# A change to a kernel

A Trainium2 kernel in Tile. Each change is traced through the code before it is run; then its result is given, and at the end why.

## The inputs

From the reference program:

~~~python
D_MODEL = 1024
BATCH = 1
SEQ = 512
DEPTH = 2
GRID_W = 64
CTX_LEN = 256
N_MIXERS = 2
N_ATTN_LAYERS = (DEPTH + 1) // 2
N_SSM_LAYERS = DEPTH // 2
EPS = 1e-6
HEAD_DIM = 64
N_HEADS = D_MODEL // HEAD_DIM
N_KV_HEADS = N_HEADS // 4
Q_PER_KV = N_HEADS // N_KV_HEADS
Q_DIM = N_HEADS * HEAD_DIM
QKV_DIM = (N_HEADS + 2 * N_KV_HEADS) * HEAD_DIM
WINDOW = 128
BLOCK = 128
ROPE_FREQS = HEAD_DIM // 4
ROPE_BASE = 10000.0
D_INNER = 2 * D_MODEL
SSM_HEAD_DIM = 64
SSM_HEADS = D_INNER // SSM_HEAD_DIM
SSM_GROUPS = 8
HEADS_PER_GROUP = SSM_HEADS // SSM_GROUPS
D_STATE = 128
D_CONV = 3
CHUNK = 128
CONV_DIM = D_INNER + 2 * SSM_GROUPS * D_STATE
IN_PROJ_DIM = D_INNER + CONV_DIM + 2 * SSM_HEADS
D_FF = ((8 * D_MODEL // 3 + 255) // 256) * 256
kernel_name = "hybrid_swa_ssd_diffusion_trunk"
F32 = jnp.float32
_drawn_inputs = setup_inputs
def setup_inputs(seed: int = 0) -> dict:
    key = jax.random.key(seed)
    ks = jax.random.split(key, 24)
    nrm = lambda k, shape, s: jax.random.normal(k, shape, F32) * s
    dt_init = jnp.exp(jax.random.uniform(ks[16], (N_SSM_LAYERS, 2, SSM_HEADS), F32,
                                         minval=math.log(1e-3), maxval=math.log(1e-1)))
    return {
        "x": nrm(ks[0], (BATCH, SEQ, D_MODEL), 1.0),
        "c": nrm(ks[1], (BATCH, D_MODEL), 1.0),
        "ctx": nrm(ks[2], (BATCH, CTX_LEN, D_MODEL), 1.0),
        "c_ctx": nrm(ks[3], (D_MODEL,), 1.0),
        "ada_w": nrm(ks[4], (DEPTH, D_MODEL, 6 * D_MODEL), 0.5 * D_MODEL ** -0.5),
        "ada_b": nrm(ks[5], (DEPTH, 6 * D_MODEL), 0.01),
        "norm_mix_g": 1.0 + nrm(ks[6], (DEPTH, D_MODEL), 0.05),
        "norm_ffn_g": 1.0 + nrm(ks[7], (DEPTH, D_MODEL), 0.05),
        "attn_w_qkv": nrm(ks[8], (N_ATTN_LAYERS, D_MODEL, QKV_DIM), D_MODEL ** -0.5),
        "attn_w_o": nrm(ks[9], (N_ATTN_LAYERS, Q_DIM, D_MODEL), Q_DIM ** -0.5),
        "attn_sinks": nrm(ks[10], (N_ATTN_LAYERS, N_HEADS), 1.0),
        "ssm_w_in": nrm(ks[11], (N_SSM_LAYERS, D_MODEL, IN_PROJ_DIM), D_MODEL ** -0.5),
        "ssm_conv_w": nrm(ks[12], (N_SSM_LAYERS, D_CONV, CONV_DIM), D_CONV ** -0.5),
        "ssm_conv_b": nrm(ks[13], (N_SSM_LAYERS, CONV_DIM), 0.01),
        "ssm_dt_bias": dt_init + jnp.log(-jnp.expm1(-dt_init)),
        "ssm_A_log": jnp.log(jax.random.uniform(ks[14], (N_SSM_LAYERS, 2, SSM_HEADS), F32, minval=1.0, maxval=16.0)),
        "ssm_D": 1.0 + nrm(ks[15], (N_SSM_LAYERS, SSM_HEADS), 0.1),
        "ssm_norm_g": 1.0 + nrm(ks[17], (N_SSM_LAYERS, D_INNER), 0.05),
        "ssm_w_out": nrm(ks[18], (N_SSM_LAYERS, D_INNER, D_MODEL), D_INNER ** -0.5),
        "ffn_w_gate": nrm(ks[19], (DEPTH, D_MODEL, D_FF), D_MODEL ** -0.5),
        "ffn_w_up": nrm(ks[20], (DEPTH, D_MODEL, D_FF), D_MODEL ** -0.5),
        "ffn_w_down": nrm(ks[21], (DEPTH, D_FF, D_MODEL), D_FF ** -0.5),
        "final_norm_g": 1.0 + nrm(ks[22], (D_MODEL,), 0.05),
    }
def setup_inputs(seed=0):
    import zlib
    import numpy as np
    out = dict(_drawn_inputs(seed))
    spreads = {}
    factors = {'ada_b': 3.406,
     'norm_mix_g': 2.797,
     'attn_sinks': 64.0,
     'ssm_conv_b': 8.0,
     'ssm_D': 44.944,
     'ssm_norm_g': 3.928}
    for name, (base, spread) in spreads.items():
        noise = np.random.default_rng([zlib.crc32(name.encode()), seed]).standard_normal(out[name].shape)
        drawn = base * np.exp(spread * noise) if base else spread * noise
        out[name] = __import__('jax').numpy.asarray(drawn.astype(out[name].dtype))
    for name, factor in factors.items():
        out[name] = (out[name] * factor).astype(out[name].dtype)
    return out
~~~

## The kernel

This version passes the check below. Parts that the changes do not touch are left out, as marked.

~~~python
from contextlib import ExitStack
import numpy as np
import concourse.bass as bass
import concourse.tile as tile
from concourse import mybir
from concourse._compat import with_exitstack
F32 = mybir.dt.float32
F32R = mybir.dt.float32r
AF = mybir.ActivationFunctionType
ALU = mybir.AluOpType
AX = mybir.AxisListType
PSUM = bass.MemoryType.PSUM
P = 128
D = 1024
KT = D // P
L = 512
NL = L // P
C = 256
NC_ = C // P
NT = NL + NC_
# ... lines 21 to 25 left out
G = 8
def shape_consts():
# ... lines 28 to 37 left out
    row, col = np.floor(pos / 64).astype(np.float32), (pos % 64).astype(np.float32)
    inv = (np.float32(10000.0) ** (-np.arange(16, dtype=np.float32) / np.float32(16))).astype(np.float32)
    ang = np.stack([row, col], axis=-1)[:, :, None].astype(np.float32) * inv
# ... lines 41 to 45 left out
class Weights:
# ... lines 47 to 60 left out
    def split(self, ap, gain=None, eng=None):
        nc = self.nc
        t = self.load(ap)
        n = ap.shape[1] * ap.shape[2]
        self.at += self.at % 2
        hi, lo = self.slot(), self.slot()
        if gain is None:
            nc.scalar.copy(out=hi[:, :n], in_=t[:, :n])
            (eng or nc.vector).tensor_tensor(out=lo[:, :n], in0=t[:, :n], in1=hi[:, :n].bitcast(F32), op=ALU.subtract)
        else:
            m = n // ap.shape[1]
            for i in range(ap.shape[1]):
                sl = slice(i * m, (i + 1) * m)
                g = gain[:, i:i + 1]
                nc.scalar.activation(out=hi[:, sl], in_=t[:, sl], func=AF.Copy, scale=g)
                nc.vector.scalar_tensor_tensor(out=lo[:, sl], in0=t[:, sl], scalar=g, in1=hi[:, sl].bitcast(F32),
                                               op0=ALU.mult, op1=ALU.subtract)
        return hi, lo
    def strassen(self, pairs, order, eng):
# ... lines 80 to 84 left out
        def put(i, j, src):
            hi, lo = f[i, j]
            nc.scalar.copy(out=hi, in_=src)
            nc.vector.tensor_tensor(out=lo, in0=src, in1=hi.bitcast(F32), op=ALU.subtract)
# ... lines 89 to 105 left out
def kernel_body(ctx: ExitStack, tc: tile.TileContext, x, c, ctx_in, c_ctx, ada_w, ada_b,
# ... lines 107 to 110 left out
    xs = [x[0, t * P:(t + 1) * P, :] for t in range(NL)] + [ctx_in[0, t * P:(t + 1) * P, :] for t in range(NC_)]
# ... lines 112 to 123 left out
        nc.tensor.matmul(ps, lhsT=ah, rhs=bh, start=start, stop=False)
        nc.tensor.matmul(ps, lhsT=ah, rhs=bl, start=False, stop=False)
        nc.tensor.matmul(ps, lhsT=al, rhs=bh, start=False, stop=stop)
# ... lines 127 to 140 left out
    pt = es_k.enter_context(tc.tile_pool(name="ptK", bufs=1, space=PSUM, reuse_waits="tile"))
    pk = es_k.enter_context(tc.tile_pool(name="pkA", bufs=6, space=PSUM, reuse_waits="tile"))
    with tc.tile_pool(name="init", bufs=1) as ip:
# ... lines 144 to 161 left out
        tp = pk.tile([P, 512], F32, tag="kv", name="tpA")
        nc.tensor.transpose(tp[:, 0:48], rowsA, ident[0:48, 0:48])
        nc.vector.tensor_copy(out=vecA, in_=tp[:, 0:48])
# ... lines 165 to 175 left out
    gates = {(i, j): dram.tile([2, D], F32, name=f"gate_{i}_{j}") for i in range(2) for j in (2, 5)}
    mod = {(i, j): cp.tile([P, 2, 8], F32, name=f"mod_{i}_{j}") for i in range(2) for j in range(6)}
    mod_gain = {(i, 1): gmix[i] for i in range(2)} | {(i, 4): gffn[i] for i in range(2)}
    def ada_steps(layer, ja, jb, ch, pp, slots=None):
        nm = f"{layer}_{ja}_{ch}"
        slots = slots or [(raw, "raw")]
        ps = pp.tile([P, 512], F32, tag="ada", name=f"ada_{nm}")
# ... lines 183 to 200 left out
        tp = ps
        for q in range(4):
            nc.tensor.transpose(tp[:, q * P:(q + 1) * P], sb[:, q * P:(q + 1) * P], ident)
        part = small.tile([P, 4, 2], F32, tag="adap", name=f"adap_{nm}")
        nc.vector.tensor_reduce(out=part, in_=tp.rearrange("p (q g s) -> p q s g", q=4, g=4)[:, :, 0:2, :], axis=AX.X, op=ALU.add)
# ... lines 206 to 222 left out
        for _ in ada_steps(*a):
            pass
    def rms(xt, junk, n, name):
        ss = small.tile([P, 1], F32, tag="ss", name=f"ss_{name}")
        nc.scalar.activation(out=junk, in_=xt, func=AF.Square, accum_out=ss)
# ... lines 228 to 236 left out
    def norm_steps(xt, v, layer, j, dst, name):
        xn = pools["nrm"].tile([P, D], F32, tag="xn", name=f"xn_{name}")
        r = rms(xt, xn, D, name)
        nc.vector.tensor_scalar(out=xn, in0=xt, scalar1=r, scalar2=None, op0=ALU.mult)
        yield
        for hf in range(2):
            ps = psum["c"].tile([P, 512], F32, name=f"ntr_{name}_{hf}")
# ... lines 244 to 262 left out
    def turn_oldest(keep=0):
        if len(lag) > keep:
            for _ in lag.pop(0):
                pass
    def on_pe():
        es = ExitStack()
        es.enter_context(tc.manual_schedule(engines={mybir.EngineType.PE}))
        return es
# ... lines 271 to 280 left out
        def tile(self, shape, dt, tag=None, name=None, bufs=None):
            return self.pool.tile(shape, dt, tag=self.tag, name=name, **self.kw)
    tr_ps = PP(pt, "t")
    def col_unit(w, kk, c0):
        return W.split(w[kk * 256:(kk + 1) * 256, c0:c0 + 512].rearrange("(k p) n -> p k n", p=P))
# ... lines 286 to 295 left out
    def load_x(t):
        xn[t] = early.tile([P, D], F32, name=f"xn0_{t}", bufs=1)
        nc.sync.dma_start(out=xn[t], in_=xs[t])
        sq = early.tile([P, D], F32, tag="sq", name=f"sq0_{t}", bufs=1)
        r = rms(xn[t], sq, D, f"l0_{t}")
        nc.vector.tensor_scalar(out=xn[t], in0=xn[t], scalar1=r, scalar2=None, op0=ALU.mult)
        hh[t] = hp.tile([P, KT, P], F32R, tag="hi", name=f"h0hi_{t}")
        hl[t] = hp.tile([P, KT, P], F32R, tag="lo", name=f"h0lo_{t}")
# ... lines 304 to 366 left out
    es_e.close()
# ... lines 368 to 373 left out
        ps = kvp[t]
# ... lines 375 to 381 left out
    def k_turn(t, pools):
        k0 = (t - NL) * P if t >= NL else C + t * P
        for i, dst in enumerate((kth, ktl)):
            tp = pools[i].tile([P, 512], F32R, tag="t", name=f"ktp_{t}_{i}")
            for g in range(4):
                nc.tensor.transpose(tp[:, g * P:(g + 1) * P], kk_of[t][:, i, g], identr)
            nc.scalar.copy(out=dst[:, :, k0:k0 + P], in_=tp.rearrange("p (g k) -> p g k", g=4).bitcast(F32))
# ... lines 389 to 396 left out
    def q_evac(w):
        t, b = work[w]
        ps = qps.pop(w)
# ... lines 400 to 404 left out
    def q_turn(w, i):
# ... lines 406 to 408 left out
        tp = pt.tile([P, 512], F32R, tag="t", name=f"qtp_{t}_{b}_{i}")
        for r in range(4):
            nc.tensor.transpose(tp[:, r * P:(r + 1) * P], qhl[w][:, 4 * i + r], identr)
        nc.scalar.copy(out=qT[t, b][:, 4 * i:4 * i + 4, :], in_=tp.rearrange("p (g k) -> p g k", g=4).bitcast(F32))
    qw = [col_units(w_qkv[0], 0), col_units(w_qkv[0], 512)]
    work = [(t, b) for t in (4, 5, 0, 1, 2, 3) for b in range(2)]
    es_m = on_pe()
# ... lines 416 to 430 left out
    es_k.close()
    pt = es_a.enter_context(tc.tile_pool(name="ptA", bufs=3, space=PSUM, reuse_waits="tile"))
    tr_ps = PP(pt, "t")
    pg = es_a.enter_context(tc.tile_pool(name="pgA", bufs=3, space=PSUM, reuse_waits="tile"))
    psS = es_a.enter_context(tc.tile_pool(name="psS", bufs=1, space=PSUM, reuse_waits="tile"))
# ... lines 436 to 439 left out
    def scores(t, b, h0, nh):
        q = qT[t, b]
        g = 2 * b + h0 // 4
        nm = f"{t}_{b}_{h0}"
        k_lo, k_hi = max(0, t - 1), min(NL - 1, t + 1)
        n = len(keys_of(t)) * P
        hd = slice(8 * b + h0, 8 * b + h0 + nh)
# ... lines 447 to 449 left out
        if t >= NL:
            S = psS.tile([P, 1024], F32, tag="S", name=f"S_{nm}")
            for r in range(nh):
                for i, kk in enumerate((kth, ktl)):
                    nc.tensor.matmul(S[:, r * C:(r + 1) * C], lhsT=q[:, h0 + r, :], rhs=kk[:, g, 0:C], start=i == 0, stop=i == 1)
            sv = S.rearrange("p (r n) -> p r n", r=nh)
            nc.vector.tensor_reduce(out=mx, in_=sv, axis=AX.X, op=ALU.max)
            nc.scalar.copy(out=pr[:, :, :n], in_=sv)
            yield
        for r in range(nh if t < NL else 0):
            S = psS.tile([P, 1024], F32, tag="S", name=f"S_{nm}_{r}")
            pv = pr[:, r, :n]
            for i, kk in enumerate((kth, ktl)):
                nc.tensor.matmul(S[:, 256:512], lhsT=q[:, h0 + r, :], rhs=kk[:, g, 0:C], start=i == 0, stop=i == 1)
                nc.tensor.matmul(S[:, 512:512 + n - C], lhsT=q[:, h0 + r, :],
                                 rhs=kk[:, g, C + k_lo * P:C + (k_hi + 1) * P], start=i == 0, stop=i == 1)
            sv = S[:, 256:256 + n]
# ... lines 467 to 476 left out
        soft[t, b, h0] = (pr, neg)
        yield
    def weights(t, b, h0, nh):
        pr, neg = soft[t, b, h0]
        nm = f"{t}_{b}_{h0}"
# ... lines 482 to 494 left out
    def values(t, b, h0, nh):
        pr, _ = soft.pop((t, b, h0))
        keys = keys_of(t)
        g = 2 * b + h0 // 4
        nm = f"{t}_{b}_{h0}"
        w = nh * P
        turned = []
        def turn(k0):
            kts = keys[k0:k0 + 4 // nh]
            m = w * len(kts)
            tp = pt.tile([P, 512], F32, tag="t", name=f"ptp_{nm}_{k0}")
            for a in range(len(kts)):
                for r in range(nh):
                    nc.tensor.transpose(tp[:, a * w + r * P:a * w + (r + 1) * P], pr[:, r, (k0 + a) * P:(k0 + a + 1) * P], ident)
            ph = late.tile([P, 512], F32, tag="ph", name=f"ph_{nm}_{k0}", bufs=3)
            evac(ph[:, :m], tp[:, :m])
            turned.append(ph)
        def use(k0):
            if b == 0 and h0 == 0 and k0 == 0:
                oh[t] = hp.tile([P, KT, P], F32R, tag="hi", name=f"ohi_{t}")
                ol[t] = hp.tile([P, KT, P], F32R, tag="lo", name=f"olo_{t}")
            if h0 % 4 == 0 and k0 == 0:
                po[t, g] = pg.tile([P, 512], F32, tag="g", name=f"po_{t}_{g}")
            dst = po[t, g][:, 64 * (h0 % 4):64 * (h0 % 4) + 64 * nh].rearrange("p (a q) -> p a q", q=P)
            ph = turned[k0 * nh // 4]
            for a, kt in enumerate(keys[k0:k0 + 4 // nh]):
                pv = ph[:, w * a:w * a + w].rearrange("p (a e q) -> p e a q", e=2, q=P)
                for e in range(2):
                    nc.tensor.matmul(dst[64 * e:64 * e + 64], lhsT=vt[kt][:, g, :], rhs=pv[:, e], start=k0 + a == 0,
                                     stop=k0 + a == len(keys) - 1)
            if k0 + 4 // nh >= len(keys) and (h0 + nh) % 4 == 0:
                pov = po.pop((t, g))[:, 0:2 * P].rearrange("p (a q) -> p a q", a=2)
# ... lines 527 to 530 left out
        return [lambda k0=k0: turn(k0) for k0 in ks], [lambda k0=k0: use(k0) for k0 in ks]
    seq, first_of = [], []
    for w, (t, b) in enumerate(work):
        nh = 2 if t < NL else 4
        first_of.append(len(seq))
        seq += [(t, b, h0, nh) for h0 in range(0, 8, nh)]
# ... lines 537 to 541 left out
    turns = []
    for w in range(2, len(work)):
        g_ = [(99, -9, lambda k=k, w=w: q_gemm(w, k, pg), w) for k in range(KT)]
        g_[-1] = (99, -9, lambda w=w: (q_gemm(w, KT - 1, pg), q_evac(w)), w)
        fill += g_[:2] + turns + g_[2:]
        turns = [(first_of[w] - (3 if w < 4 else 3), first_of[w - 1] - 2, lambda w=w, i=i: q_turn(w, i), -w) for i in range(2)]
        if w in (6, 7, 9, 10):
            fill += ada_pieces(*adas.pop(0))
    fill += ada_pieces(*adas.pop(0)) + turns
    while adas:
        fill += [(len(seq) - 2,) + f_[1:] for f_ in ada_pieces(*adas.pop(0))]
    owed = [0.0]
    def filler(i, share):
        need = max([(p_ + 1) / (f_[0] - i) if f_[0] > i else 99 for p_, f_ in enumerate(fill)] or [0])
        owed[0] += need * share
        while owed[0] >= 0.5:
            k_ = next((k for k, f_ in enumerate(fill) if f_[1] <= i), None)
            if k_ is None or any(f_[3] and f_[3] < 0 and (fill[k_][3] or 0) + f_[3] >= 2 for f_ in fill[:k_]):
                break
            f_ = fill.pop(k_)
            f_[2]()
            owed[0] -= 1
            if f_[3] is None:
                break
        owed[0] = min(owed[0], 1)
    def fill_now(n):
        for _ in range(n):
            fill.pop(0)[2]()
    for _ in scores(*seq[0]):
# ... lines 571 to 576 left out
    for _ in scores(*seq[1]):
# ... lines 578 to 584 left out
    for i, u in enumerate(seq):
# ... lines 586 to 594 left out
        for f_ in rest:
            f_()
# ... lines 597 to 601 left out
        for f_ in turn[2:]:
            f_()
        filler(i, 1 / 3)
        for f_ in use[1:-1]:
            f_()
        rest = use[-1:]
    for f_ in rest:
        f_()
    for f_ in fill:
        f_[2]()
    es_a.close()
    gp = ctx.enter_context(tc.tile_pool(name="gate", bufs=1, side="right", reuse_waits="tile"))
    es_q = ExitStack()
    hq = es_q.enter_context(tc.tile_pool(name="hQ", bufs=1, side="right", reuse_waits="tile"))
    es_n = ExitStack()
    pools["nrm"] = es_n.enter_context(tc.tile_pool(name="nrm0", bufs=2, side="right", reuse_waits="tile"))
    es_b = ExitStack()
    tb = es_b.enter_context(tc.tile_pool(name="tB", bufs=2, reuse_waits="tile"))
    pm = ctx.enter_context(tc.tile_pool(name="pm", bufs=2, space=PSUM, reuse_waits="tile"))
    psum = {k: PP(pm, k) for k in "abcd"}
    x_mid = dram.tile([NT, P, D], F32, name="x_mid")
# ... lines 623 to 633 left out
    def load_gate(layer, j, n):
        r = []
        for v in range(n):
            t = gp.tile([P, D], F32, tag=f"g{v}", name=f"gate_{layer}_{j}_{v}")
# ... lines 638 to 640 left out
    def add_gated(xt, ps, gate, hf, tmp, name):
# ... lines 642 to 644 left out
        nc.gpsimd.tensor_tensor(out=xt[:, sl], in0=xt[:, sl], in1=g, op=ALU.add)
    class Blocks:
# ... lines 647 to 649 left out
        def col(self, t):
# ... lines 651 to 655 left out
        def put(self, j, ks, src):
            hi, lo = [x_[:, ks] for x_ in self.f[j]]
            nc.scalar.copy(out=hi, in_=src)
            nc.vector.tensor_tensor(out=lo, in0=src, in1=hi.bitcast(F32), op=ALU.subtract)
# ... lines 660 to 679 left out
    h2 = Blocks([[0, 1, 4], [2, 3, 5]], [[hq.tile([P, 4, 384], F32R, name=f"h2_{i}{e}") for e in "hl"] for i in range(4)])
    G1 = load_gate(0, 2, 2)
    wo = [[W.split(w_o[0][kk * 256:(kk + 1) * 256, hf * 512:(hf + 1) * 512].rearrange("(k p) n -> p k n", p=P),
                   eng=nc.gpsimd if kk % 2 else nc.vector) for kk in range(4)] for hf in range(2)]
    x1 = {}
    for t, hf in [(t, hf) for t in (4, 0, 1, 5) for hf in range(2)] + [(t, hf) for hf in range(2) for t in (2, 3)]:
        v = 0 if t < NL else 1
        if hf == 0:
            x1[t] = tb.tile([P, D], F32, tag="x1", name=f"x1_{t}")
            nc.scalar.dma_start(out=x1[t], in_=xs[t])
        ps = psum["ab"[hf]].tile([P, 512], F32, name=f"wo_{t}_{hf}")
# ... lines 691 to 694 left out
        add_gated(x1[t], ps, G1[v], hf, tb, f"o_{t}_{hf}")
        if hf == 1 and t != 3 or hf == 0 and t == 2:
            turn_oldest()
        if hf == 1:
            nc.scalar.dma_start(out=x_mid[t], in_=x1[t])
            norm_later(x1[t], v, 0, 3, h2.dst(t), f"l0f_{t}")
    es_b.close()
    es_o.close()
    es_w.close()
# ... lines 704 to 708 left out
    def ffn(layer, h, extra, acc, xt, gate, es, sections, order, between, up_done, finish, mid):
        nt = len(xt)
# ... lines 711 to 718 left out
        def parts(a, m):
            r = pair(F32R, m)
            for (ah, al), (_, u_) in zip(r, a):
# ... lines 722 to 724 left out
        def up_first():
            a = pair(F32, "f0")
            us = [[[x_.rearrange("p (k n) -> p k n", k=KT) for x_ in W.split(src(w, m))] for w in (ffn_gate, ffn_up)] for m in range(2)]
            for e in range(8):
                y_, x_, i = e // 4, e // 2 % 2, e % 2
                ps = psum["ad"[e % 2]].tile([P, 512], F32, name=f"p_{layer}_{y_}_{x_}_{i}")[:, 0:nh]
# ... lines 731 to 746 left out
        def up_strassen(m):
# ... lines 748 to 750 left out
            for e, (i, j) in enumerate(seq):
                (c11, c12), (c21, c22) = [[a[x_][i][:, s_] for s_ in q] for x_ in range(2)]
                ps = psum["ac"[e % 2]].tile([P, 512], F32, name=f"p_{layer}_{m}_{i}_{j}")[:, 0:nh]
# ... lines 754 to 768 left out
        for si, size in enumerate(sections):
# ... lines 770 to 777 left out
            wd = [W.split(ffn_down[layer][m * P:(m + 1) * P, :].unsqueeze(1)) for m in ms]
# ... lines 779 to 782 left out
            def down(t, hf, i0, i1):
                if i0 == 0:
                    pd[t, hf] = psum["bd"[hf]].tile([P, 512], F32, name=f"pd_{layer}_{si}_{t}_{hf}")
                c0 = h.col(t)
# ... lines 787 to 792 left out
            for t, hf in groups:
# ... lines 794 to 798 left out
                elif si == 0:
# ... lines 800 to 804 left out
    xp = es_x.enter_context(tc.tile_pool(name="xres", bufs=1, reuse_waits="tile"))
    xt = []
    for t in range(NT):
        xt.append(xp.tile([P, D], F32, name=f"y_{t}"))
# ... lines 809 to 811 left out
    def ada_between(m):
        if m == 4:
            G2.extend(load_gate(0, 5, 2))
        if m == 18:
            for e, t in enumerate((4, 5, 0, 1, 2, 3)):
                r = raw.tile([P, D], F32, tag="raw", name=f"xr_{t}")
                nc.sync.dma_start(out=r, in_=x_mid[t])
                nc.gpsimd.tensor_tensor(out=xt[t], in0=xt[t], in1=G2[0 if t < NL else 1], op=ALU.mult)
                nc.vector.tensor_tensor(out=xt[t], in0=xt[t], in1=r, op=ALU.add)
        if m in [1,3,5,7,9,11,13,15,17,19] and chunks:
            ada_chunk(*chunks.pop(0), psum["d"], slots)
    es_t = ExitStack()
    def after_attention(e):
        if e < 2:
            turn_oldest()
        if e == 7:
            es_m[0].close()
    def more():
        es_n.close()
        ht = es_t.enter_context(tc.tile_pool(name="hT", bufs=1, side="right", reuse_waits="tile"))
        tmp = [xt[t][:, 0:768] for t in (5, 4, 3, 2, 1)]
        return ([[ht.tile([P, 4, 384], F32R, name=f"h2_{i}{e}") for e in "hl"] for i in range(4, 7)],
                [t_.rearrange("p (k n) -> p k n", k=2) for t_ in tmp])
    def up_done():
        es_t.close()
        es_q.close()
        pools["hr"] = ctx.enter_context(tc.tile_pool(name="hR", bufs=1, side="right", reuse_waits="tile"))
        pools["gt"] = ctx.enter_context(tc.tile_pool(name="gt", bufs=2, side="right", reuse_waits="tile"))
        pools["hc"] = es_h.enter_context(tc.tile_pool(name="hC", bufs=1, side="right", reuse_waits="tile"))
        pools["nrm"] = es_n1.enter_context(tc.tile_pool(name="nrm", bufs=2, side="right", reuse_waits="tile"))
        es_m[0] = on_pe()
    es_h, es_n1 = ExitStack(), ExitStack()
    hD = []
    def first_norm(t, hf, ps, tf):
        add_gated(xt[t], ps, G2[0 if t < NL else 1], hf, pools["gt"], f"d_0_{t}_{hf}")
# ... lines 847 to 850 left out
        turn_oldest(keep=1)
        for k_ in LA[t]:
            if k_ == "n":
                steps.append(ada_steps(*chunks.pop(0), psum["d"], slots))
            next(steps[-1], None)
        if t < NL:
            nc.scalar.dma_start(out=x_mid[t], in_=xt[t])
        norm_later(xt[t], 0 if t < NL else 1, 1, 0, h_slice(hD, t), f"l1_{t}")
    es_m = [es_m]
    steps = []
    LA = dict(zip((4, 5, 0, 1, 2, 3), "ns,s,ns,s,,".split(",")))
    es_f = ExitStack()
    ffn(0, h2, more, xt, xt, G2, es_f, [2]*9+[4], [4, 5, 0, 1, 2, 3], ada_between, up_done, first_norm, after_attention)
    es_f.close()
    es_x.close()
    es_w.close()
    es_ada.close()
# ... lines 868 to 885 left out
    sp = es_s.enter_context(tc.tile_pool(name="sp", bufs=2, reuse_waits="tile"))
    def dt_step():
        wh, wl = W.split(w_in[0][:, 6144:6208].rearrange("(k p) n -> p k n", p=P))
# ... lines 889 to 894 left out
        for n, hs, off in ((L, hD[0:2], 0), (C, hD[2:4], L)):
            ps = psum["a"].tile([P, 512], F32, name=f"dt_{n}")
# ... lines 897 to 899 left out
        tp = psum["d"].tile([P, 512], F32, name="dtT")
        for t in range(NT):
            nc.tensor.transpose(tp[:, t * 64:(t + 1) * 64], raw_dt[:, t * P:(t + 1) * P], ident[0:64, 0:64])
        nc.vector.tensor_copy(out=xv, in_=tp[:, :m])
# ... lines 904 to 918 left out
        pc = psum["b"].tile([P, 512], F32, name="cum_ps")
# ... lines 920 to 925 left out
        ptot = psum["b"].tile([P, 512], F32, name="tot_ps")
# ... lines 927 to 929 left out
        pe = psum["b"].tile([P, 512], F32, name="end_ps")
        pev = pe[:, 0:384].rearrange("p (t c) -> p t c", t=NT)
        for d in range(2):
            cs_ = slice(32 * d, 32 * d + 32)
            nc.tensor.matmul(pev[:, 0:NL, cs_], lhsT=tri[2 + d], rhs=da[:, 0:NL, cs_], start=True, stop=True)
            for u in range(2):
                t = NL + u
                far = u == d
                nc.tensor.matmul(pev[:, t, cs_], lhsT=tri[2 + d], rhs=da[:, t, cs_], start=True, stop=not far)
                if far:
                    nc.tensor.matmul(pev[:, t, cs_], lhsT=tri[4], rhs=da[:, NL + 1 - u, cs_], start=False, stop=True)
        nc.scalar.activation(out=dtw, in_=pev, func=AF.Exp)
        nc.vector.tensor_tensor(out=dtw, in0=dtw, in1=dt, op=ALU.mult)
        ct = psum["d"].tile([P, 512], F32, name="cumT")
        for t in range(NL):
            nc.tensor.transpose(ct[0:64, t * P:(t + 1) * P], cum[:, t, :], ident)
        rows = ta[0:64, 0:L]
        nc.scalar.copy(out=rows, in_=ct[0:64, :])
        nc.sync.dma_start(out=cum_rows.rearrange("d h n -> (d h) n"), in_=rows)
    def fm_unit(c0):
        wh, wl = W.split(w_in[0][:, c0:c0 + P].rearrange("(k p) n -> p k n", p=P))
        return wh.rearrange("p (k n) -> p k n", k=KT), wl.rearrange("p (k n) -> p k n", k=KT)
    def fm_gemm(unit, ctx_part, name):
        n = C if ctx_part else L
        hs = hD[2:4] if ctx_part else hD[0:2]
        ps = psum["a"].tile([P, 512], F32, name=name)
        for k in range(KT):
            mm3(ps[:, :n], unit[0][:, k, :], unit[1][:, k, :], hs[0][:, k, :], hs[1][:, k, :], k == 0, k == KT - 1)
        return ps
    def conv(ps, n, f, dst):
        u = sp.tile([P, 512], F32, tag="u", name=f"u_{f}_{n}")
        nc.scalar.copy(out=u[:, :n], in_=ps[:, :n])
        ps = u
        nc.scalar.activation(out=dst, in_=ps[:, :n], func=AF.Identity, bias=conv_bias[:, f:f + 1], scale=conv_taps[1][:, f:f + 1])
        nc.vector.scalar_tensor_tensor(out=dst[:, 1:n], in0=ps[:, 0:n - 1], scalar=conv_taps[0][:, f:f + 1], in1=dst[:, 1:n],
                                       op0=ALU.mult, op1=ALU.add)
        nc.vector.scalar_tensor_tensor(out=dst[:, 0:n - 1], in0=ps[:, 1:n], scalar=conv_taps[2][:, f:f + 1], in1=dst[:, 0:n - 1],
                                       op0=ALU.mult, op1=ALU.add)
        nc.scalar.activation(out=dst, in_=dst, func=AF.Silu)
    def project(g):
        r = {}
        r["xt"] = sp.tile([P, NL, 256], F32, tag="xt", name=f"xt_{g}")
        r["xc"] = sp.tile([P, NC_, 256], F32, tag="xc", name=f"xc_{g}")
        r["bt"] = sp.tile([P, NL, P], F32, tag="bt", name=f"bt_{g}")
        r["bc"] = sp.tile([P, NC_, P], F32, tag="bc", name=f"bc_{g}")
        r["B"] = sp.tile([P, L], F32, tag="B", name=f"B_{g}")
        r["C"] = sp.tile([P, L], F32, tag="C", name=f"C_{g}")
        r["z"] = sp.tile([P, NL, 256], F32, tag="z", name=f"z_{g}")
        units = {}
        def unit_of(c0):
            if c0 not in units:
# ... lines 981 to 987 stand in the diff
        def x_gemm(i):
            m = 2 * g + i
            xf = sp.tile([P, L], F32, tag="xf", name=f"xf_{g}_{i}")
            conv(fm_gemm(unit_of(DIN + m * P), False, f"px_{g}_{i}"), L, m, xf)
            return lambda: to_rows(xf, NL, r["xt"][:, :, i * P:(i + 1) * P], f"xT_{g}_{i}", nc.vector.tensor_copy)
        def xc_gemm(i):
            m = 2 * g + i
            xcf = sp.tile([P, C], F32, tag="xcf", name=f"xcf_{g}_{i}")
            conv(fm_gemm(unit_of(DIN + m * P), True, f"pxc_{g}_{i}"), C, m, xcf)
            return lambda: to_rows(xcf, NC_, r["xc"][:, :, i * P:(i + 1) * P], f"xcT_{g}_{i}", nc.scalar.copy)
        def b_gemm():
            conv(fm_gemm(unit_of(2 * DIN + g * P), False, f"pb_{g}"), L, 16 + g, r["B"])
            return lambda: to_rows(r["B"], NL, r["bt"], f"bT_{g}", nc.scalar.copy)
        def bc_gemm():
# ... lines 1002 to 1015 stand in the diff
            if not zu:
                for i in range(2):
                    zu.append(W.split(w_in[0][i * 512:(i + 1) * 512, g * 256:(g + 1) * 256].rearrange("(k p) n -> p k n", p=P)))
            ps = psum["a"].tile([P, 512], F32, name=f"pz_{g}_{t}")
            hh_, hl_ = h_slice(hD, t)
            for k in range(KT):
                wh, wl = zu[k // 4]
# ... lines 1023 to 1030 stand in the diff
        mh, ml = [], []
        def bc64(ap):
            return ap.unsqueeze(2).broadcast_to([P, 4, 64])
        cb = [sp.tile([P, NL, P], F32, tag=f"cb{d}", name=f"cb_{g}_{d}", bufs=1) for d in range(2)]
        H = sp.tile([P, NL, 2, 256], F32, tag="H", name=f"H_{g}", bufs=1)
        def cb_step():
            ps = psum["b"].tile([P, 512], F32, name=f"cb_ps_{g}")
            for t in range(NL):
                nc.tensor.matmul(ps[:, t * P:(t + 1) * P], lhsT=r["B"][:, t * P:(t + 1) * P], rhs=r["C"][:, t * P:(t + 1) * P],
                                 start=True, stop=True)
            for d in range(2):
                nc.vector.tensor_tensor(out=cb[d], in0=ps.rearrange("p (t i) -> p t i", t=NL),
                                        in1=tri[d].unsqueeze(1).broadcast_to([P, NL, P]), op=ALU.mult)
        def weighted(src, t, dirs, name):
            xw = sp.tile([P, 2, 256], F32, tag="xw", name=name)
            for d in dirs:
# ... lines 1047 to 1057 stand in the diff
            to = t + 1 if d == 0 else t - 1
            dst = H[:, to, d, :]
# ... lines 1060 to 1084 stand in the diff
            e = R[:, 0]
            nc.vector.tensor_tensor(out=e, in0=e, in1=cum[:, :, col:col + 1].broadcast_to([P, NL, P]), op=ALU.subtract)
            for t in range(NL):
                nc.vector.scalar_tensor_tensor(out=e[:, t, :], in0=R[:, 1, t, :], scalar=cum[:, t, 32 + col:33 + col], in1=e[:, t, :],
                                               op0=ALU.subtract, op1=ALU.min)
            nc.scalar.activation(out=e, in_=e, func=AF.Exp)
            w = sp.tile([P, NL, P], F32, tag="w", name=f"w_{g}_{h}")
            nc.gpsimd.tensor_tensor(out=w, in0=cb[0], in1=dt[:, 0:NL, col:col + 1].broadcast_to([P, NL, P]), op=ALU.mult)
            for t in range(NL):
# ... lines 1094 to 1099 stand in the diff
                nc.tensor.matmul(py[:, t, :], lhsT=w[:, t, :], rhs=r["xt"][:, t, hs], start=True, stop=True)
            nc.vector.scalar_tensor_tensor(out=y[:, :, h, :], in0=r["xt"][:, :, hs], scalar=dskip[:, col:col + 1], in1=py,
                                           op0=ALU.mult, op1=ALU.add)
        def out_step(t):
            po = psum["b"].tile([P, 512], F32, name=f"po_{g}_{t}")
            nc.tensor.matmul(po, lhsT=r["C"][:, t * P:(t + 1) * P], rhs=H[:, t].rearrange("p d f -> p (d f)"), start=True, stop=True)
            yo = sp.tile([P, 2, 4, 64], F32, tag="yo", name=f"yo_{g}_{t}")
            pov = po.rearrange("p (d h f) -> p d h f", d=2, h=4)
            ev = ecum[:, t, :].rearrange("p (d c) -> p d c", d=2)[:, :, 4 * g:4 * g + 4].unsqueeze(3).broadcast_to([P, 2, 4, 64])
            nc.vector.tensor_tensor(out=yo, in0=pov, in1=ev, op=ALU.mult)
            yt = y[:, t]
            nc.gpsimd.tensor_tensor(out=yo[:, 0], in0=yo[:, 0], in1=yo[:, 1], op=ALU.add)
            nc.gpsimd.tensor_tensor(out=yt, in0=yt, in1=yo[:, 0], op=ALU.add)
            yf = sp.tile([P, 256], F32, tag="yf", name=f"yf_{g}_{t}")
            nc.vector.tensor_tensor(out=yf, in0=yt.rearrange("p h f -> p (h f)"), in1=r["z"][:, t, :], op=ALU.mult)
# ... lines 1115 to 1124 stand in the diff
        for q in range(2):
            yr = pool.tile([P, 512], F32, name=f"yr_{half}_{t}_{q}")
            c0 = half * D + q * 512
            nc.scalar.dma_start(out=yr, in_=y_mid[t][:, c0:c0 + 512])
            tp = psum[banks].tile([P, 512], F32, name=f"yT_{half}_{t}_{q}")
            for i in range(4):
                nc.tensor.transpose(tp[:, i * P:(i + 1) * P], yr[:, i * P:(i + 1) * P], ident)
            tv = tp.rearrange("p (k n) -> p k n", k=4)
            dh, dl = [x_[:, 4 * q:4 * q + 4, t * P:(t + 1) * P] for x_ in dst]
            nc.scalar.copy(out=dh, in_=tv)
            nc.vector.tensor_tensor(out=dl, in0=tv, in1=dh.bitcast(F32), op=ALU.subtract)
    def wout_units(half, hf):
        return [W.split(w_out[0][kk * 256:(kk + 1) * 256, hf * 512:(hf + 1) * 512].rearrange("(k p) n -> p k n", p=P),
                        gain=gssm[:, 2 * kk:2 * kk + 2]) for kk in range(4 * half, 4 * half + 4)]
    def wout_gemm(half, hf, t, units, src, bank, tmp):
        ps = psum[bank].tile([P, 512], F32, name=f"so_{half}_{t}_{hf}")
        for k in range(KT):
            wh, wl = units[k // 2]
# ... lines 1143 to 1154 stand in the diff
        xt += [x2[:, 0, :], x2[:, 1, :]]
    mine = ssd(G - 1, r)
    yA = h_tiles("yA", False)
    G1 = load_gate(1, 2, 1)
    un = [wout_units(0, 0)]
    for t in range(NL):
# ... lines 1161 to 1168 stand in the diff
    for t in range(2):
        wout_gemm(0, 1, t, un[1], yA, "a", PP(sp, "xf"))
    es_s.close()
    es_w = ExitStack()
    w2 = es_w.enter_context(tc.tile_pool(name="w2b", bufs=4, reuse_waits="tile"))
    W.pools = [w1, w2]
    hx = es_w.enter_context(tc.tile_pool(name="hX", bufs=1, reuse_waits="tile"))
    es_y = ExitStack()
    yp = es_y.enter_context(tc.tile_pool(name="yT", bufs=1, reuse_waits="tile"))
    ty = es_y.enter_context(tc.tile_pool(name="tY", bufs=2, reuse_waits="tile"))
    yB = [yp.tile([P, KT, L], F32R, name=f"yB_{n}") for n in range(2)]
    for t in range(NL):
        y_transposed(1, t, yB, PP(ty, "yr"), "d")
    for t in range(2, NL):
        wout_gemm(0, 1, t, un[1], yA, "a", ty)
    units = [wout_units(1, hf) for hf in range(2)]
    hv = [x_.rearrange("p k n -> p (k n)").rearrange("p (j k n) -> j p k n", j=4, k=4) for x_ in h_tiles("hF", False)]
    hF = Blocks([[0, 1], [2, 3]], [[x_[j] for x_ in hv] for j in range(4)])
    for t in range(NL):
        for hf in range(2):
            wout_gemm(1, hf, t, units[hf], yB, "b", ty)
        turn_oldest()
        norm_later(xt[t], 0, 1, 3, hF.dst(t), f"l1f_{t}")
    es_y.close()
    G2 = load_gate(1, 5, 1)
    es_f = ExitStack()
    xp = es_f.enter_context(tc.tile_pool(name="fgp", bufs=1, reuse_waits="tile"))
    fg = xp.tile([P, D], F32, name="fg")
    nc.scalar.dma_start(out=fg, in_=final_g.partition_broadcast(P))
    outs = {}
    def finish(t, hf, ps, tf):
        sl = slice(hf * 512, hf * 512 + 512)
        if hf == 0:
            outs[t] = tf.tile([P, D], F32, tag="xn", name=f"out_{t}", bufs=2), small.tile([P, 2], F32, tag="fs", name=f"fs_{t}")
        o, ss = outs[t]
        nc.vector.tensor_tensor(out=o[:, sl], in0=ps, in1=G2[0][:, sl], op=ALU.mult)
        nc.vector.tensor_tensor(out=xt[t][:, sl], in0=xt[t][:, sl], in1=o[:, sl], op=ALU.add)
        nc.scalar.activation(out=o[:, sl], in_=xt[t][:, sl], func=AF.Square, accum_out=ss[:, hf:hf + 1])
        nc.gpsimd.tensor_scalar(out=ss[:, hf:hf + 1], in0=ss[:, hf:hf + 1], scalar1=1.0 / D, scalar2=ss[:, 0:1] if hf else EPS,
                                op0=ALU.mult, op1=ALU.add)
        (nc.vector if hf else nc.gpsimd).tensor_tensor(out=xt[t][:, sl], in0=xt[t][:, sl], in1=fg[:, sl], op=ALU.mult)
        if hf == 0:
            return
        rr = small.tile([P, 1], F32, tag="rstd", name=f"rstd_fin_{t}")
        nc.gpsimd.tensor_tensor(out=rr, in0=ss[:, 1:2], in1=half, op=ALU.pow)
        for i in range(2):
            sl = slice(i * 512, i * 512 + 512)
            if i:
                nc.scalar.mul(out=o[:, sl], in_=xt[t][:, sl], mul=rr)
            else:
                nc.vector.tensor_scalar(out=o[:, sl], in0=xt[t][:, sl], scalar1=rr, scalar2=None, op0=ALU.mult)
            (nc.scalar if i and t == NL - 1 else nc.sync).dma_start(out=out[0, t * P:(t + 1) * P, sl], in_=o[:, sl])
    ys = []
    def after_ssm(e):
        if e == 1:
            turn_oldest()
    def more1():
        es_n1.close()
        yp1 = es_f.enter_context(tc.tile_pool(name="y1", bufs=1, side="right", reuse_waits="tile"))
        ys.extend(yp1.tile([P, D], F32, name=f"ys_{t}") for t in range(NL))
        tmp = [ys[t][:, c0:c0 + 512].rearrange("p (k n) -> p k n", k=2) for t, c0 in ((3, 0), (3, 512), (2, 0), (2, 512), (1, 0))]
        return [[hx.tile([P, 4, L // 2], F32R, name=f"hF_{i}{e}") for e in "hl"] for i in range(4, 7)], tmp
    def settle(m):
        if m == 18:
            for t in range(NL):
                nc.gpsimd.tensor_tensor(out=ys[t], in0=ys[t], in1=G2[0], op=ALU.mult)
                nc.vector.tensor_tensor(out=xt[t], in0=xt[t], in1=ys[t], op=ALU.add)
    ffn(1, hF, more1, ys, xt, G2, es_f, [2]*9+[4], [0, 1, 2, 3], settle, lambda: es_m.__setitem__(0, on_pe()), finish, after_ssm)
    es_m[0].close()
    es_f.close()
    es_w.close()
    es_h.close()
# ... lines 1241 to 1243 left out
def kernel(**inputs):
# ... lines 1245 to 1249 left out
    named += list(zip(("const_base", "const_att", "const_ssm"), shape_consts()))
    for name, a in named:
        arrays[f"in_{name}_dram"] = a
        args.append(nc.dram_tensor(f"in_{name}_dram", a.shape, mybir.dt.from_np(a.dtype), kind="ExternalInput").ap())
    args.append(nc.dram_tensor("out_0_dram", (1, L, D), F32, kind="ExternalOutput").ap())
# ... lines 1255 to 1258 left out
~~~

## The check

Each version is built for the chip and then run in the instruction-level simulator with its race detector on. The run must end, and the outputs must be finite and agree with the reference within bounds. A version can fail by a data race, a semaphore race, a deadlock, NaN or inf, wrong values, a read of memory that it has not written, or a refusal by the build. The simulator fills memory that was never written with NaN and refuses most reads of bytes that still belong to an earlier tile. Tile gives a tile its slot at its first write; tiles of one tag take their slots in the order in which the code first writes them, while other ready work may be reordered; a deadlock over slots is found when the kernel is built. The race detector takes semaphore waits and drains, with what follows from them, as order. Queue order serves between TensorE's matmuls and transposes, except in the row-tile case below; on another engine it does not order a compute instruction's write after an earlier compute instruction's read, whatever the distance. It also counts as data races, when nothing orders them, two engines on one PSUM bank and 32-partition quadrant, reads included; two matmuls from different row tiles of one tiling mode into one bank and quadrant; and two Pool instructions in which different Q7 cores both read or both write the same 16 partitions, the cores being counted from each operand's start partition. A wait on an engine's compute instruction covers its earlier compute instructions. Most reads of SBUF or PSUM bytes last written under another tensor's name are refused, padding included.

## Change 1, to the kernel above

~~~diff
--- before.py
+++ after.py
@@ -981,7 +981,7 @@
                 units[c0] = fm_unit(c0)
             return units[c0]
         def to_rows(src, n, dst, name, eng):
-            tp = psum["d"].tile([P, 512], F32, name=name)
+            tp = psum["c"].tile([P, 512], F32, name=name)
             for t in range(n):
                 nc.tensor.transpose(tp[:, t * P:(t + 1) * P], src[:, t * P:(t + 1) * P], ident)
             eng(out=dst, in_=tp[:, 0:n * P].rearrange("p (t f) -> p t f", t=n))
@@ -1002,14 +1002,7 @@
             xcf = sp.tile([P, C], F32, tag="xcf", name=f"bcf_{g}")
             conv(fm_gemm(unit_of(2 * DIN + g * P), True, f"pbc_{g}"), C, 16 + g, xcf)
             return lambda: to_rows(xcf, NC_, r["bc"], f"bcT_{g}", nc.scalar.copy)
-        def both(lat, con):
-            for f_ in [lat(), con()]:
-                f_()
-        def x_step(i):
-            both(lambda: x_gemm(i), lambda: xc_gemm(i))
-        def b_step():
-            both(b_gemm, bc_gemm)
-        def c_step():
+        def c_gemm():
             conv(fm_gemm(fm_unit(2 * DIN + 1024 + g * P), False, f"pcc_{g}"), L, 24 + g, r["C"])
         zu = []
         def z_step(t):
@@ -1023,8 +1016,10 @@
                 sl = slice((k % 4) * 256, (k % 4) * 256 + 256)
                 mm3(ps[:, 0:256], hh_[:, k, :], hl_[:, k, :], wh[:, sl], wl[:, sl], k == 0, k == KT - 1)
             nc.scalar.activation(out=r["z"][:, t, :], in_=ps[:, 0:256], func=AF.Silu)
-        steps = [lambda: x_step(0), lambda: x_step(1), b_step, c_step] + [lambda t=t: z_step(t) for t in range(NL)]
-        r["alone"] = [lambda: x_gemm(0)(), lambda: x_gemm(1)(), lambda: b_gemm()(), lambda: xc_gemm(0)(), lambda: xc_gemm(1)(), lambda: bc_gemm()()]
+        steps = {"x0": lambda: x_gemm(0), "x1": lambda: x_gemm(1), "k0": lambda: xc_gemm(0), "k1": lambda: xc_gemm(1),
+                 "b": b_gemm, "bc": bc_gemm, "c": c_gemm} | {f"z{t}": lambda t=t: z_step(t) for t in range(NL)}
+        r["alone"] = [lambda: x_gemm(0)(), lambda: x_gemm(1)(), lambda: b_gemm()(), lambda: xc_gemm(0)(), lambda: xc_gemm(1)(), lambda: bc_gemm()(),
+                      c_gemm] + [lambda t=t: z_step(t) for t in range(NL)]
         return r, steps
     def ssd(g, r):
         hd = slice(4 * g, 4 * g + 4)
@@ -1047,11 +1042,14 @@
                 nc.gpsimd.tensor_tensor(out=xw[:, d].rearrange("p (h f) -> p h f", h=4), in0=src.rearrange("p (h f) -> p h f", h=4),
                                         in1=bc64(dtw[:, t, 32 * d + 4 * g:32 * d + 4 * g + 4]), op=ALU.mult)
             return xw
+        wt = {}
+        def ctx_weigh():
+            for u in range(NC_):
+                wt[NL + u] = weighted(r["xc"][:, u, :], NL + u, (0, 1), f"xwc_{g}_{u}")
         def ctx_step():
             ps = psum["b"].tile([P, 512], F32, name=f"hc_{g}")
             for u in range(NC_):
-                xw = weighted(r["xc"][:, u, :], NL + u, (0, 1), f"xwc_{g}_{u}")
-                nc.tensor.matmul(ps, lhsT=r["bc"][:, u, :], rhs=xw.rearrange("p d f -> p (d f)"), start=u == 0, stop=u == NC_ - 1)
+                nc.tensor.matmul(ps, lhsT=r["bc"][:, u, :], rhs=wt[NL + u].rearrange("p d f -> p (d f)"), start=u == 0, stop=u == NC_ - 1)
             nc.scalar.copy(out=H[:, 0, 0, :], in_=ps[:, 0:256])
             nc.scalar.copy(out=H[:, NL - 1, 1, :], in_=ps[:, 256:512])
         def advance(ps_half, t, d):
@@ -1060,25 +1058,21 @@
             nc.gpsimd.tensor_tensor(out=dst.rearrange("p (h f) -> p h f", h=4), in0=H[:, t, d, :].rearrange("p (h f) -> p h f", h=4),
                                     in1=bc64(dec[:, t, 32 * d + 4 * g:32 * d + 4 * g + 4]), op=ALU.mult)
             nc.vector.tensor_tensor(out=dst, in0=ps_half, in1=dst, op=ALU.add)
-        def state_step():
-            S = {}
-            for t in (0, 3, 1, 2):
-                dirs = (0,) if t == 0 else (1,) if t == NL - 1 else (0, 1)
-                xw = weighted(r["xt"][:, t, :], t, dirs, f"xw_{g}_{t}")
-                lo, hi = 256 * dirs[0], 256 * dirs[-1] + 256
-                ps = psum["b"].tile([P, 512], F32, name=f"st_{g}_{t}")
-                nc.tensor.matmul(ps[:, lo:hi], lhsT=r["bt"][:, t, :], rhs=xw.rearrange("p d f -> p (d f)")[:, lo:hi], start=True, stop=True)
-                S[t] = ps
-                if t == 0:
-                    advance(ps[:, 0:256], 0, 0)
-                elif t == 3:
-                    advance(ps[:, 256:512], 3, 1)
-            advance(S[1][:, 0:256], 1, 0)
-            advance(S[2][:, 256:512], 2, 1)
-            advance(S[2][:, 0:256], 2, 0)
-            advance(S[1][:, 256:512], 1, 1)
+        dirs_of = {0: (0,), 1: (0, 1), 2: (0, 1), 3: (1,)}
+        S = {}
+        def state_weigh(*ts):
+            for t in ts:
+                wt[t] = weighted(r["xt"][:, t, :], t, dirs_of[t], f"xw_{g}_{t}")
+        def state_step(*ts):
+            for t in ts:
+                lo, hi = 256 * dirs_of[t][0], 256 * dirs_of[t][-1] + 256
+                S[t] = psum["b"].tile([P, 512], F32, name=f"st_{g}_{t}")
+                nc.tensor.matmul(S[t][:, lo:hi], lhsT=r["bt"][:, t, :], rhs=wt[t].rearrange("p d f -> p (d f)")[:, lo:hi], start=True, stop=True)
+            for t, d in ((0, 0), (3, 1)) if 0 in ts else ((1, 0), (2, 1), (2, 0), (1, 1)):
+                advance(S[t][:, 256 * d:256 * d + 256], t, d)
         y = sp.tile([P, NL, 4, 64], F32, tag="y", name=f"y_{g}", bufs=1)
-        def head_step(h):
+        ws = {}
+        def head_weigh(h):
             col = 4 * g + h
             R = sp.tile([P, 2, NL, P], F32, tag="R", name=f"R_{g}_{h}", bufs=RB)
             nc.sync.dma_start(out=R.rearrange("p d t i -> p d (t i)"), in_=cum_rows[:, col, :].partition_broadcast(P))
@@ -1094,6 +1088,9 @@
                 nc.vector.scalar_tensor_tensor(out=w[:, t, :], in0=cb[1][:, t, :], scalar=dt[:, t, 32 + col:33 + col],
                                                in1=w[:, t, :], op0=ALU.mult, op1=ALU.add)
             nc.vector.tensor_tensor(out=w, in0=e, in1=w, op=ALU.mult)
+            ws[h] = w
+        def head_step(h):
+            col, w = 4 * g + h, ws[h]
             py = psum["d"].tile([P, 512], F32, name=f"py_{g}_{h}")[:, 0:256].rearrange("p (t f) -> p t f", t=NL)
             hs = slice(h * 64, h * 64 + 64)
             for t in range(NL):
@@ -1115,10 +1112,13 @@
             rr = rms(yf, yo[:, 1].rearrange("p h f -> p (h f)"), 256, f"y_{g}_{t}")
             nc.vector.tensor_scalar(out=yf, in0=yf, scalar1=rr, scalar2=None, op0=ALU.mult)
             nc.scalar.dma_start(out=y_mid[t][:, g * 256:(g + 1) * 256], in_=yf)
-        return [cb_step, ctx_step, state_step] + [lambda h=h: head_step(h) for h in range(4)] + [lambda t=t: out_step(t) for t in range(NL)]
+        return {"cb": cb_step, "xw": ctx_weigh, "X": ctx_step, "w03": lambda: state_weigh(0, 3), "w12": lambda: state_weigh(1, 2),
+                "s03": lambda: state_step(0, 3), "s12": lambda: state_step(1, 2)} | \
+            {f"e{h}": lambda h=h: head_weigh(h) for h in range(4)} | {f"h{h}": lambda h=h: head_step(h) for h in range(4)} | \
+            {f"o{t}": lambda t=t: out_step(t) for t in range(NL)}
     r, steps = project(0)
     es_m[0].close()
-    start = dict(zip("xybpqr3zwuv", r["alone"] + steps[3:])) | {"T": turn_oldest, "D": dt_step}
+    start = dict(zip("xybpqr3zwuv", r["alone"])) | {"T": turn_oldest, "D": dt_step}
     for s_ in "TTzpwquvD3ybxr":
         start[s_]()
     def y_transposed(half, t, dst, pool, banks):
@@ -1143,12 +1143,20 @@
             sl = slice((k % 2) * 512, (k % 2) * 512 + 512)
             mm3(ps, src[0][:, k, t * P:(t + 1) * P], src[1][:, k, t * P:(t + 1) * P], wh[:, sl], wl[:, sl], k == 0, k == KT - 1)
         add_gated(xt[t], ps, G1[0], hf, tmp, f"so_{half}_{t}_{hf}")
+    ROUND = ("cb e0 xw x0 X w03 k0 e1 x1 Tx0 Tk0 s03 w12 k1 h0 e2 s12 b Tx1 Tk1 h1 e3 bc c Tb h2 z0 Tbc o0 z1 h3 o1 z2 o2 z3 o3").split()
     for g in range(G - 1):
+        es_m[0] = on_pe()
         nr, steps = project(g + 1)
-        table = dict(zip("CXSabcdopqr", ssd(g, r))) | dict(zip("0123wxyz", steps))
-        for s_ in "C0Xac2b1Sx3ywdpzoqr":
-            table[s_]()
+        own, turns = ssd(g, r), {}
+        for s_ in ROUND:
+            if s_[0] == "T":
+                turns.pop(s_[1:])()
+            elif s_ in own:
+                own[s_]()
+            else:
+                turns[s_] = steps[s_]()
         r = nr
+        es_m[0].close()
     xt = []
     for n in ("ctx_hi", "ctx_lo"):
         x2 = pools["hc"].tile([P, 2, D], F32, tag=n, name=f"xs_{n}")
@@ -1161,8 +1169,8 @@
         nc.scalar.dma_start(out=xt[t], in_=x_mid[t])
     for t in range(NL):
         y_transposed(0, t, yA, PP(sp, "u"), "a")
-    for s_ in mine:
-        s_()
+    for s_ in "cb xw X e0 h0 e1 h1 w03 s03 w12 s12 e2 h2 e3 h3 o0 o1 o2 o3".split():
+        mine[s_]()
     for t in range(NL):
         wout_gemm(0, 0, t, un[0], yA, "a", PP(sp, "xf"))
     un.append(wout_units(0, 1))
~~~

### Trace

1. The diff in order.
 - `to_rows`: its PSUM tile moves from tag "d" to tag "c" of pool `pm` (2 banks per tag, four tags, 8 banks).
 - `both`, `x_step`, `b_step` go. `c_step` becomes `c_gemm`, with the same body.
 - `steps` becomes a dict of gemms, most returning a turn closure. `r["alone"]` grows to 6 + 1 + 4 = 11 entries.
 - `ctx_weigh` / `ctx_step` split: tag "xw" tiles go into dict `wt`, and PSUM tag "b" is used.
 - `state_step` splits into `state_weigh(*ts)` and `state_step(*ts)`: tag "xw", PSUM tag "b", tile `H`.
 - `head_step` splits into `head_weigh` (tags "R", "w") and `head_step` (PSUM "d", writes `y`).
 - `ssd` returns a dict. `start` zips the longer `alone`.
 - The main loop walks `ROUND` inside `on_pe()`. The tail walks its own string over `mine`.

2. `start`. The letters `xybpqr3zwuv` number 11, matching the 11 entries: x, y, b, p, q, r for the six, 3 = `c_gemm`, z w u v = z0..z3. The string `TTzpwquvD3ybxr` uses each once, with T twice. All of group 0's r tiles are written before round 0.

3. Names in `ROUND`. The `T` test comes first, and the rest of the token names a turn: Tx0, Tk0, Tx1, Tk1, Tb, Tbc. Each is popped after x0, k0, x1, k1, b, bc. Do own keys shadow step keys? Own keys are cb, xw, X, w03, w12, s03, s12, e*, h*, o*; step keys are x0, x1, k0, k1, b, bc, c, z*. None are shared. `c_gemm` returns None, stored and never called. Dispatch is sound.

4. Tag "xw" with bufs=2. xw writes two tiles, X reads both; w03 writes two, s03 reads both; w12 writes two, s12 reads both. In `ROUND` the order is xw, X, w03, s03, w12, s12, so each pair has its reader before the next pair's first write. No slot cycle under the fixed PE order.

5. Tags "xf" and "xcf", 2 slots by default. x0 and x1 take the xf slots, turned by Tx0 and Tx1. For xcf: k0, Tk0, k1, Tk1, bc, Tbc. At most two are live. Tag "w": e0, e1, then h0 before e2, h1 before e3, then h2, h3. At most two are live, so this fits too.

6. PSUM "b": cb, hc, then st_0 and st_3, each read by `advance` in the same call; then st_1 and st_2, whose four advances follow both matmuls; then po_t. Two tiles suffice. PSUM "c": each to_rows tile is drained at once by `eng`. PSUM "d": py is drained within `head_step`. These rotations close.

7. `H` for group g. X writes H[:,0,0] and H[:,3,1]. s03 advances (0,0) to H[:,1,0] and (3,1) to H[:,2,1]. s12 runs (1,0) to H[:,2,0], (2,1) to H[:,1,1], (2,0) to H[:,3,0], (1,1) to H[:,0,1]. Every source is written before its read, and all eight halves exist before o0.

8. `y`, `sp.tile([P, NL, 4, 64], ..., tag="y", bufs=1)`. The writer is `out=y[:, :, h, :]` in `head_step(h)`: one head's 64 columns for all four t. The reader is in `out_step(t)`: `yt = y[:, t]`, then `nc.gpsimd.tensor_tensor(out=yt, in0=yt, in1=yo[:, 0], op=ALU.add)`. That operand covers all four heads, 256 columns. Do all four `h` tokens precede the first `o`? The string's tail is `... h1 e3 bc c Tb h2 z0 Tbc o0 z1 h3 o1 z2 o2 z3 o3`. o0 stands before h3.

9. Round g=0 by hand at o0. The instructions issued for `y_0` are head writes 0, 1, 2. `y[:, 0, 3, :]`, 256 bytes per partition at columns 192..255 of the t=0 row, has no writer under the name `y_0`. Does anything else write it, such as a memset or e3? e3 is `head_weigh(3)`, which fills `w` and `ws[3]` only; the write to `y` stays in `head_step(3)`. No printed line writes `y` elsewhere, and tiles named `y_{g}` are new per group, so even later rounds would have only group g-1's bytes there.

10. Can the scheduler move h3 ahead of o0? Dependencies come from the traced order: o0's add reads and writes `yt` before h3's write is traced, so h3's write is ordered after it. `on_pe()` also fixes PE order, with o0's matmul before h3's. The read is therefore unwritten on every schedule. The bytes are either never written in the kernel (NaN) or belong to an earlier tile. Either way this is a read of memory that `y_0` has not written.

11. The values would be wrong as well. The add's result in head 3 flows through `yf` times z, then `rms` over 256 columns, then into `y_mid`. h3 afterwards overwrites `y[:, 0, 3, :]`, but the row for t=0 has already been consumed. o1, o2 and o3 follow h3 and are complete.

12. Old order for comparison: `C0Xac2b1Sx3ywdpzoqr` has heads a, c, b, d all before p, o, q, r. The removed order supplied exactly the property that `ROUND` lacks. The tail string for group 7, `e2 h2 e3 h3 o0 ...`, keeps it, so only the seven rounds of the loop are affected.

13. Remaining places. `es_m[0]` is closed before `start` and reopened and closed per round, balanced. `cb` (bufs=1) is last read in e3, before the next round's cb. The first r tiles of group g+2 come in round g+1, after group g's last reader. The definition of RB is not printed; nothing above rests on it.

14. Weighing. Slots, banks and dispatch hold. One fault is certain on every schedule: in round 0, `out_step(0)` reads head 3 of `y_0` before `head_step(3)` writes it. No build rule seen refuses it, and the order is well defined, so it is no race. The refused or unwritten read comes before any value comparison. The forecast is a failure by a read of unwritten or stale tile memory, with NaN as the nearest alternative label.

Verdict before the run: it reads memory that it has not written, or goes out of bounds (chance of passing: 3 in 100).

### Result

The version read memory that it had not written, or went out of bounds.

~~~text
RuntimeError: Attempt to read data for sbuf tensor y_0_9701 (id: 1186) accessed memory that's potentially conflicting with
  - dt_b_9392 (line 890, id: 1161)
~~~

## Trying a fix

Steps 8 to 10 found this fault. The message's y_0_9701 (id: 1186) is tile `y_0`; dt_b_9392 (line 890, id: 1161) is the earlier tile whose bytes remain under the unwritten head 3 columns. `ROUND` must place `h3` before `o0`; the tail string already does.

~~~diff
--- before.py
+++ after.py
@@ -1144,5 +1144,5 @@
             mm3(ps, src[0][:, k, t * P:(t + 1) * P], src[1][:, k, t * P:(t + 1) * P], wh[:, sl], wl[:, sl], k == 0, k == KT - 1)
         add_gated(xt[t], ps, G1[0], hf, tmp, f"so_{half}_{t}_{hf}")
-    ROUND = ("cb e0 xw x0 X w03 k0 e1 x1 Tx0 Tk0 s03 w12 k1 h0 e2 s12 b Tx1 Tk1 h1 e3 bc c Tb h2 z0 Tbc o0 z1 h3 o1 z2 o2 z3 o3").split()
+    ROUND = ("cb e0 xw x0 X w03 k0 e1 x1 Tx0 Tk0 s03 w12 k1 h0 e2 s12 b Tx1 Tk1 h1 e3 bc c Tb h2 z0 Tbc h3 z1 o0 o1 z2 o2 z3 o3").split()
     for g in range(G - 1):
         es_m[0] = on_pe()
~~~

All four `h` tokens now precede `o0`, so every column that `out_step` adds to has a writer under the group's own name, in all seven rounds. `h3` still follows `e3`. Its PSUM tile has tag "d", the `z` tiles tag "a" and the `o` tiles tag "b", so no rotation gains a live tile. The fixed PE order keeps every producer first. What remains is a later fault that this read, met in round 0, could have hidden. Chance of passing: 90 in 100.

The patched version passed the check.

The run confirms that with `h3` before `o0` the whole check passes, with no later fault behind the first; the patched version was not run on a chip. The patch cures the fault and keeps the split steps and turns. It gives up `o0` as work between `Tbc` and `z1`. Placing `z1` before `o0` was not needed for the cure, and neither move was tested alone. The tail string needs no mending.

## Why change 1 failed

The rule that decides is the checker's: most reads of bytes last written under another tensor's name are refused, this one among them. The message names no reading instruction; by the code it is the add in `out_step(0)`, the first instruction of the round that reads `y_0`. Before the change the loop's string ran all four heads ahead of `p`, the first `out_step`.

A chip would be harmed too (not run). By the code, stale bytes in head 3 enter `yf` and `rms` over 256 columns, so the whole t=0 row block of that group in `y_mid` is wrong.

The trace in hindsight. The forecast was right, and by the real cause. Step 8 decided it by setting the token order against the full-width read of `yt`; steps 9 and 10 closed the escapes through `e3` and rescheduling. Step 9 is loose in two details: `head_weigh(3)` also fills `R`, and `out_step`'s add also writes `y`, though after reading it. The recounts hold: 11 entries in `alone`, 256 bytes per partition and row for the missing head, eight halves of `H`, seven rounds. Step 10 left open whether the bytes were NaN or another tile's; the run showed another tile's, and where that tile is allocated is not printed. Step 11's wrong values are a consequence of the same fault, which the patched version lacks. That version's pass also agrees with steps 3 to 7 finding no fault in dispatch, slots or states.

To carry over. When a step list is rewritten as a hand-written order, check for each tile filled in slices by several steps that every slice writer stands before the first step that reads the full width, and do not count a split-off preparation step (`e3`) as the write (`h3`).
